# A change to a kernel

A Trainium2 kernel in Tile. Each change is traced through the code before it is run; then its result is given, and at the end why.

## The inputs

From the reference program:

~~~python
D_MODEL = 1024
BATCH = 1
SEQ = 512
DEPTH = 1
CHUNK = 64
D_BRANCH = D_MODEL // 2
D_CONV = D_BRANCH
CONV_WIDTH = 3
D_RWKV = D_BRANCH
RWKV_HEAD_DIM = 64
RWKV_HEADS = D_RWKV // RWKV_HEAD_DIM
DECAY_LORA = 64
AICL_LORA = 64
GATE_LORA = 128
MEM_LEN = 256
MEM_HEADS = 4
D_MEM = D_BRANCH
MEM_HEAD_DIM = D_MEM // MEM_HEADS
N_BRANCH = 3
D_IN_PROJ = 3 * D_CONV + 3 * D_RWKV + D_MEM
N_GROUPS = 8
EXPERTS_PER_GROUP = 8
N_EXPERTS = N_GROUPS * EXPERTS_PER_GROUP
TOP_K = 2
D_EXPERT = 512
ROUTE_BLOCK = 128
NORM_EPS = 1e-6
GN_EPS = 64e-5
kernel_name = "hybrid_conv_rwkv7_memxattn_hmoe_block"
~~~

The reference program's inputs, by name, type and shape:

~~~text
x: float32 [1, 512, 1024]
mem: float32 [1, 256, 1024]
g_mix: float32 [1, 1024]
g_mem: float32 [1, 1024]
w_in: float32 [1, 1024, 3584]
conv_w: float32 [1, 512, 3]
mu_rkv: float32 [1, 3, 512]
mu_wag: float32 [1, 3, 1024]
w_lora1: float32 [1, 1024, 64]
w_lora2: float32 [1, 64, 512]
w0: float32 [1, 512]
a_lora1: float32 [1, 1024, 64]
a_lora2: float32 [1, 64, 512]
a0: float32 [1, 512]
g_lora1: float32 [1, 1024, 128]
g_lora2: float32 [1, 128, 512]
k_k: float32 [1, 512]
k_a: float32 [1, 512]
r_k: float32 [1, 8, 64]
ln_x_w: float32 [1, 512]
ln_x_b: float32 [1, 512]
w_kv_mem: float32 [1, 1024, 1024]
w_branch: float32 [1, 3, 512, 1024]
w_gate: float32 [1, 1024, 3072]
b_gate: float32 [1, 3072]
w_o: float32 [1, 1024, 1024]
g_ffn: float32 [1, 1024]
w_router_group: float32 [1, 1024, 8]
b_router_group: float32 [1, 8]
w_router_expert: float32 [1, 1024, 64]
b_router_expert: float32 [1, 64]
w_exp_gate: float32 [1, 64, 1024, 512]
w_exp_up: float32 [1, 64, 1024, 512]
w_exp_down: float32 [1, 64, 512, 1024]
g_final: float32 [1024]
~~~

## The kernel

This version passes the check below. Parts that the changes do not touch are left out, as marked.

~~~python
from contextlib import ExitStack
from itertools import chain, islice
import concourse.bass as bass
import concourse.tile as tile
from concourse import mybir
from concourse._compat import with_exitstack
F32 = mybir.dt.float32
F32R = mybir.dt.float32r
I32 = mybir.dt.int32
U32 = mybir.dt.uint32
AF = mybir.ActivationFunctionType
OP = mybir.AluOpType
AX = mybir.AxisListType
BF = mybir.dt.bfloat16
PSUM = bass.MemoryType.PSUM
T, D, MEM = 512, 1024, 256
NT, ND = T // 128, D // 128
HD, C, NC = 64, 64, 8
DEC = 0.6065306597126334
EPS, GN_EPS = 1e-6, 64e-5
def _spans(widths):
    out, o = {}, 0
    for n, w in widths:
        out[n] = (o, o + w)
        o += w
    return out, o
_COLS = [("g_mix", 8), ("g_mem", 8), ("mu_wag", 24), ("conv_w", 12), ("mu_rkv", 12), ("w0", 4),
         ("a0", 4), ("k_k", 4), ("k_a", 4), ("r_k", 4), ("b_gate", 24), ("g_ffn", 8)]
PV, NPV = _spans(_COLS)
_CC = [("bones", 128), ("mask_e", 128), ("mask_o", 128), ("strict", 64), ("id2", 64)]
CC, NCC = _spans(_CC)
_RC = [("iota", 128), ("tri", 128), ("e64", 64), ("b16", 16)]
RC, NRC = _spans(_RC)
NG, NO = 32, 16
CAP = 64
EV, OD = slice(0, 64), slice(64, 128)
@with_exitstack
def block_kernel(ctx, tc, I, out, dbg=None):
    nc = tc.nc
    const = ctx.enter_context(tc.tile_pool(name="const", bufs=1))
    ident = const.tile([128, 128], F32, name="ident")
    sr = const.tile([128, 1], F32, name="sr")
    one = const.tile([128, 1], F32, name="one")
    nc.vector.memset(one, 1.0)
    nc.scalar.activation(sr, one, AF.Sqrt)
    def par(name, i=0, n=None):
        a, b = PV[name]
        return pv[:, a + i:(b if n is None else a + i + n)]
    def f(ap):
        return ap.bitcast(F32)
    cnt = [0]
    psum = ctx.enter_context(tc.tile_pool(name="psum", bufs=1, space=PSUM))
    pro = ctx.enter_context(ExitStack())
    keep = pro.enter_context(tc.tile_pool(name="keep", bufs=1))
    wpool = {"f": pro.enter_context(tc.tile_pool(name="wf", bufs=2))}
    def split(hi, lo, src):
        nc.scalar.activation(hi, src, AF.Copy)
        nc.vector.tensor_tensor(lo, src, f(hi), op=OP.subtract)
    def split_w(src, shape, tag="f"):
        n = 3 if tag == "f" else 2
        wh = wpool[tag].tile([128] + shape, F32R, name="wh", bufs=n)
        wl = wpool[tag].tile([128] + shape, F32R, name="wl", bufs=n)
        nc.scalar.activation(wh, src, AF.Copy)
        cnt[0] += 1
        eng = nc.gpsimd if cnt[0] % 3 else nc.vector
        eng.tensor_tensor(wl, src, f(wh), op=OP.subtract)
        return wh, wl
    def mm3(ps, wh, wl, xh, xl, nk, first=True, last=True, skip=False):
        for k in range(nk):
            for i, (w, x) in enumerate(((wh, xh), (wh, xl), (wl, xh))):
                nc.tensor.matmul(ps, w(k), x(k), start=first and k == 0 and i == 0,
                                 stop=last and k == nk - 1 and i == 2, skip_group_check=skip)
    def dense_t(ps, t, xh, xl, nk=8, tag="f", first=True, last=True, skip=False):
        for k0 in range(0, nk, 4):
            wh, wl = split_w(t[:, k0:k0 + 4], [4, 128], tag)
            mm3(ps, lambda k: wh[:, k], lambda k: wl[:, k], lambda k: xh(k0 + k), lambda k: xl(k0 + k), 4,
                first=first and k0 == 0, last=last and k0 + 4 == nk, skip=skip)
    def fetch(src, nk=8, tag="f"):
        ts = []
        for k0 in range(0, nk, 4):
            ts.append(wpool[tag].tile([128, 4, 128], F32, name="wsrc", bufs=4))
            nc.sync.dma_start(ts[-1], src[:, k0:k0 + 4])
        return ts
    def dense(ps, src, xh, xl, nk=8, tag="f", first=True, ts=None):
        for k0 in range(0, nk, 4):
            t = ts[k0 // 4] if ts else fetch(src[:, k0:k0 + 4], 4, tag)[0]
            dense_t(ps, t, lambda k: xh(k0 + k), lambda k: xl(k0 + k), 4, tag, first and k0 == 0, k0 + 4 == nk, not first)
    def acc_r(nm="pr", n=T):
        return psum.tile([128, n], F32, name=nm, bufs=2)
    pv = keep.tile([128, NPV], F32, name="pv")
    z = [keep.tile([128, T], F32, name=f"z{m}") for m in range(ND)]
    keep2 = pro.enter_context(ExitStack())
    yk = keep2.enter_context(tc.tile_pool(name="yk", bufs=1))
    yr = [yk.tile([128, T], F32, name=f"yr{k}") for k in range(4)]
    hpool = pro.enter_context(ExitStack())
    wpool["r"] = hpool.enter_context(tc.tile_pool(name="wr", bufs=2))
    big = hpool.enter_context(tc.tile_pool(name="big", bufs=1))
    hh = big.tile([128, ND, T], F32R, name="hh")
    hl = big.tile([128, ND, T], F32R, name="hl")
    H1 = lambda k: hh[:, k]
    H2 = lambda k: hl[:, k]
    def rows(xs, src, *ts):
        for t in ts:
            nc.sync.dma_start(xs[:, t], src[t * 128:(t + 1) * 128])
    def norm_t(pool, xs, n, g, th, tl):
        ss = pool.tile([128, n], F32, name="ss")
        for t in range(n):
            junk = pool.tile([128, D], F32, name="junk")
# ... lines 109 to 112 left out
            nc.scalar.activation(s, s, AF.Sqrt)
            nc.vector.tensor_scalar(xs[:, t], xs[:, t], s, None, op0=OP.mult)
        nk = 4 // n
        for k0 in range(0, ND, nk):
            ps = psum.tile([128, nk, n, 128], F32, name="pr" if k0 // nk % 2 else "pt", bufs=2)
# ... lines 118 to 124 left out
    rw = hpool.enter_context(tc.tile_pool(name="rw", bufs=1))
    cst = rw.tile([128, NCC], F32, name="cst")
    bones, mask_e, mask_o, strict, id2 = (cst[:, CC[n][0]:CC[n][1]] for n, _ in _CC)
    fil = hpool.enter_context(tc.tile_pool(name="fil", bufs=1))
    hpv = rw.tile([128, NPV], F32, name="hpv")
    def half(name, i):
        a = PV[name][0] + i
        return hpv[:, a:a + 1]
    def kept(nm, o, n=4, dt=F32R):
        return [keep.tile([128, T], dt, name=f"{nm}{k}", tag=f"y{o + k}") for k in range(n)]
    ymh, yml = kept("ymh", 0), kept("yml", 4)
    with ExitStack() as attn:
        kv = attn.enter_context(tc.tile_pool(name="kv", bufs=1))
        km = kv.tile([128, 2, 4, MEM], F32R, name="km")
        vm = kv.tile([128, 2, 2, 512], F32R, name="vm")
        with tc.tile_pool(name="xin", bufs=1) as xin, tc.tile_pool(name="mem", bufs=1) as mp:
            mh = mp.tile([128, ND, MEM], F32R, name="mh")
            ml = mp.tile([128, ND, MEM], F32R, name="ml")
            xm = mp.tile([128, 2, D], F32, name="xm")
            xs = xin.tile([128, NT, D], F32, name="xs")
# ... lines 145 to 153 left out
            for h in range(4):
                ps = acc_r("pr", MEM)
                dense(ps, I["w_k"][h], lambda k: mh[:, k], lambda k: ml[:, k], tag="r",
                      ts=wk[h] if h < 2 else None)
                split(km[:, 0, h], km[:, 1, h], ps)
            norm_t(xin, xs, NT, "g_mix", hh, hl)
            pvs = [psum.tile([128, T], F32, name=nm) for nm in ("pc", "pco")]
            for k in range(ND):
                wv = wpool["r"].tile([128, 512], F32, name="wv", tag="wsrc", bufs=4)
                nc.sync.dma_start(wv, I["w_v"][k * 128:(k + 1) * 128])
                wh, wl = split_w(wv, [512], "r")
                for m in range(2):
                    ms = slice(m * 128, (m + 1) * 128)
                    nc.tensor.matmul(pvs[m], mh[:, k, ms], wh, start=k == 0, stop=False)
                    nc.tensor.matmul(pvs[m], mh[:, k, ms], wl, start=False, stop=False)
# ... lines 169 to 171 left out
        at = attn.enter_context(tc.tile_pool(name="att", bufs=1))
        sc = 128.0 ** -0.5
        ah = at
        for h in range(4):
            q = ah.tile([128, 2, T], F32R, name="q", bufs=2)
# ... lines 177 to 179 left out
            P = ah.tile([128, NT, MEM], F32, name="P", bufs=2)
            st = ah.tile([128, 2, NT], F32, name="st", bufs=2)
            for t2 in range(2):
                ps = psum.tile([128, 2, MEM], F32, name="pt", bufs=2)
                for i in range(2):
                    ts = slice((2 * t2 + i) * 128, (2 * t2 + i + 1) * 128)
                    mm3(ps[:, i], lambda k: q[:, 0, ts], lambda k: q[:, 1, ts],
                        lambda k: km[:, 0, h], lambda k: km[:, 1, h], 1)
                s = st[:, :, 2 * t2:2 * t2 + 2]
                nc.vector.tensor_reduce(s[:, 0], ps, axis=AX.X, op=OP.max)
                nc.vector.tensor_scalar(s[:, 0], s[:, 0], -sc, None, op0=OP.mult)
                for i in range(2):
                    nc.scalar.activation(P[:, 2 * t2 + i], ps[:, i], AF.Exp, scale=sc, bias=s[:, 0, i:i + 1],
                                         accum_out=s[:, 1, i:i + 1])
                nc.vector.reciprocal(s[:, 1], s[:, 1])
                for i in range(2):
                    nc.vector.tensor_scalar(P[:, 2 * t2 + i], P[:, 2 * t2 + i], s[:, 1, i:i + 1], None, op0=OP.mult)
            PT = ah.tile([128, 2, 2, T], F32R, name="PT")
            for m in range(2):
# ... lines 199 to 202 left out
            ps = acc_r("pr")
            hs = slice(h * 128, (h + 1) * 128)
            mm3(ps, lambda k: vm[:, 0, k, hs], lambda k: vm[:, 1, k, hs], lambda k: PT[:, 0, k], lambda k: PT[:, 1, k], 2)
            split(ymh[h], yml[h], ps)
    nc.vector.tensor_scalar(hpv, pv, 0.5, None, op0=OP.mult)
    nc.scalar.dma_start(cst, I["cst"])
    tw = rw.tile([128, T], F32, name="tw")
    sgt = rw.tile([128, T], F32, name="sgt")
    w2 = rw.tile([128, 2, 512], F32, name="w2")
# ... lines 212 to 214 left out
    with tc.tile_pool(name="lora", bufs=1) as lo:
        w1 = lo.tile([128, 8, 256], F32, name="w1")
        for nm, c0, n in (("w_lora1", 0, 64), ("a_lora1", 64, 64), ("g_lora1", 128, 128)):
            nc.sync.dma_start(w1[:, :, c0:c0 + n], I[nm].rearrange("(k p) c -> p k c", p=128))
        wq = lo.tile([128, 8, 256], F32, name="wq")
# ... lines 220 to 223 left out
        nc.vector.tensor_tensor(w1, w1, wq, op=OP.subtract)
        for i in range(2):
            cs = slice(i * 128, (i + 1) * 128)
            ps = acc_r()
            dense_t(ps, wq[:, :, cs], H1, H2, tag="r")
            qs = lo.tile([128, 1 + T], F32, name="qs", bufs=2)
# ... lines 230 to 233 left out
            if i == 0:
                nc.vector.tensor_tensor(tw, ps, qs[:, 0:T], op=OP.add)
                nc.scalar.activation(tw[0:64], tw[0:64], AF.Tanh)
            else:
                nc.vector.tensor_tensor(sgt, ps, qs[:, 0:T], op=OP.add)
                nc.scalar.activation(sgt, sgt, AF.Tanh, scale=0.5)
                nc.vector.tensor_scalar(sgt, sgt, 0.5, 0.5, op0=OP.mult, op1=OP.add)
    omu = rw.tile([128, 12], F32, name="omu")
    nc.vector.tensor_scalar(omu, par("mu_rkv"), -1.0, 1.0, op0=OP.mult, op1=OP.add)
    lnw = rw.tile([128, 4, HD], F32, name="lnw")
    lnb = rw.tile([128, 4, HD], F32, name="lnb")
    for nm, t in (("ln_x_w", lnw), ("ln_x_b", lnb)):
        v = I[nm].rearrange("o (q e j c) -> o q e j c", q=2, e=2, j=2)
        for e, rows in ((1, EV), (0, OD)):
            nc.scalar.dma_start(t[rows].rearrange("p (q j) c -> p q j c", q=2),
                                v[:, :, e].to_broadcast([64, 2, 2, HD]))
    def rwkv_pass(rp, ps_):
        AR = rp.tile([128, 2, NC, 4, C], F32, name="AR")
        E2 = rp.tile([128, 2, 2, NC, 128], F32, name="E2")
        U = rp.tile([128, 2, NC, C], F32, name="U", tag="uy")
        V = rp.tile([128, 2, 64 + T + 64], F32, name="V")
        bon = rp.tile([128, 2, NC], F32, name="bon")
        nc.vector.memset(V[:, :, 0:64], 0.0)
        nc.vector.memset(V[:, :, 64 + T:], 0.0)
        for j in range(2):
            p = 2 * ps_ + j
            def two(nm):
                t = rp.tile([128, 2, T], F32, name=nm, tag="b4", bufs=4)
                return t[:, 0], t[:, 1]
            r, kx = two("rk")
            for i, dst in ((1, kx), (0, r), (2, V[:, j, 64:64 + T])):
                ps = acc_r()
                dense(ps, I["w_in"][12 + 4 * i + p], H1, H2, tag="r")
                sh = rp.tile([128, 1 + T], F32, name="sh")
# ... lines 268 to 271 left out
            sa = rp.tile([128, 2, T], F32, name="sa", tag="b4", bufs=4)
            sg, ai = sa[:, 0], sa[:, 1]
            twh = rp.tile([128, 2, T], F32R, name="twh", tag="BK")
# ... lines 275 to 284 left out
            for c in range(NC):
                cs = slice(c * C, c * C + C)
                nc.vector.tensor_tensor_scan(cum[:, cs], one.to_broadcast([128, C]), sg[:, cs], 0.0, OP.mult, OP.add)
            nc.scalar.activation(WI, cum, AF.Exp, scale=-DEC)
# ... lines 289 to 291 left out
            WE, IW = sg, cum
# ... lines 293 to 295 left out
            nc.tensor.matmul(ps, bones, sq, start=True, stop=True)
            nc.vector.tensor_scalar(sq, ps, 1e-24, None, op0=OP.max)
            nc.vector.reciprocal(sq, sq)
            nc.scalar.activation(sq, sq, AF.Sqrt)
# ... lines 300 to 304 left out
            pb = psum.tile([128, NC], F32, name="pr", bufs=2)
# ... lines 306 to 310 left out
            BK = rp.tile([128, NC, 2, C], F32, name="BK", tag="BK")
            def ch(t, rows):
                return t[rows].rearrange("p (c t) -> p c t", t=C)
            for rows, sa, sd, sr, sb, sk in ((EV, 0, 1, 2, 0, 1), (OD, 3, 2, 1, 1, 0)):
                nc.vector.scalar_tensor_tensor(AR[rows, j, :, sa], ch(kk, rows), -1.0, ch(WE, rows),
# ... lines 316 to 321 left out
            for c2 in range(NC // 2):
                cc = slice(2 * c2, 2 * c2 + 2)
                pts = [psum.tile([128, 2, 256], F32, name="pt", bufs=2) for e in range(2)]
                for i in range(2):
# ... lines 326 to 337 left out
        NB = 2 * NC
        Uf = U.rearrange("p j c t -> p (j c) t")
        Ub = rp.tile([128, 32, 32], F32, name="Ub", tag="b4", bufs=4)
        Xb = rp.tile([128, 32, 32], F32, name="Xb", tag="b4", bufs=4)
        for b in range(4):
            rows = slice(32 * b, 32 * b + 32)
            o = (b % 2) * 32
            src = Uf[rows, :, o:o + 32].rearrange("s c t -> s t c")
# ... lines 346 to 349 left out
        for s in range(31):
            n = 31 - s
            tmp = rp.tile([128, 256], F32, name="tmp")
# ... lines 353 to 356 left out
        X1 = rp.tile([128, 32, 32], F32, name="X1", tag="b4", bufs=4)
        XT = Ub
        Xt = rp.tile([128, NB, C], F32, name="Xt")
        nc.vector.transpose(XT.rearrange("p a b -> p (a b)"), Xb.rearrange("p a b -> p (a b)"))
        nc.vector.transpose(X1.rearrange("p a b -> p (a b)"), Xb.rearrange("p t k -> p k t"))
        for b in range(4):
            rows = slice(32 * b, 32 * b + 32)
            o = (b % 2) * 32
            nc.scalar.activation(Xt[rows, :, o:o + 32], XT[rows, :, 0:NB].rearrange("k t c -> k c t"), AF.Copy)
            if b % 2:
                nc.gpsimd.memset(Xt[rows, :, 0:32], 0.0)
        W2 = rp.tile([128, NB, 32], F32, name="W2", tag="b4", bufs=4)
        for e in range(2):
            r0, r1 = slice(64 * e, 64 * e + 32), slice(64 * e + 32, 64 * e + 64)
            pw = psum.tile([128, NB, 32], F32, name="pr", bufs=2)
            for c in range(NB):
                nc.tensor.matmul(pw[r1, c], Uf[r0, c, 32:64], X1[r0, :, c], start=True, stop=True)
            nc.scalar.activation(W2[r1], pw[r1], AF.Copy)
            pw = psum.tile([128, NB, 32], F32, name="pr", bufs=2)
# ... lines 376 to 378 left out
        Y = rp.tile([128, NC, 2, HD], F32, name="Y", tag="uy")
        bv = rp.tile([128, NC, 2, HD], F32, name="bv", tag="b4", bufs=4)
        RV = {}
        def window(w):
            pw = psum.tile([128, 2, 128], F32, name="pr", bufs=2)
            for j in range(2):
                nc.tensor.transpose(pw[:, j], V[:, j, 64 + w * C:64 + w * C + 128], ident)
            if w < NC - 1:
                RV[w + 1] = rp.tile([128, 2, 2, 2, HD], F32, name="RV", bufs=3)
                nc.scalar.activation(RV[w + 1][OD, :, 0], pw[OD, :, 0:64].unsqueeze(2).to_broadcast([64, 2, 2, HD]), AF.Copy)
            if w >= 0:
                nc.scalar.activation(RV[w][EV, :, 1], pw[EV, :, 64:128].unsqueeze(2).to_broadcast([64, 2, 2, HD]), AF.Copy)
                for rows, e in ((EV, 1), (OD, 0)):
                    nc.gpsimd.tensor_tensor(bv[rows, w], RV[w][rows, :, e, 0],
                                            bon[rows, :, w:w + 1].to_broadcast([64, 2, HD]), op=OP.mult)
        window(-1)
        window(0)
        for c in range(NC):
            R = RV[c]
            pch = psum.tile([128, 3, 2, 64], F32, name="pc")
            pco = psum.tile([128, 2, 64], F32, name="pco")
            RH = rp.tile([128, 2, HD], F32, name="RH")
            HE = ((0, EV, OD), (1, OD, EV))
            for e, rows, krows in HE:
                kr = slice(0, 128) if c else krows
                for j in range(2):
                    nc.tensor.matmul(pch[rows, 0, j], AR[kr, j, c, 3 * e], R[kr, j, e, 0], start=True, stop=True)
# ... lines 406 to 413 left out
            for e, rows, _ in HE:
                for j in range(2):
                    o = pco[:, j] if e else pch[:, 2, j]
                    nc.tensor.matmul(o, E2[:, j, e, c], R[:, j, e, 1], start=True, stop=c == 0)
                    if c:
# ... lines 419 to 425 left out
        st = rp.tile([128, 2, NC, 2], F32, name="st")
        Yq = rp.tile([128, NC, 2, HD], F32, name="Yq", tag="b4", bufs=4)
        bc = lambda a: a.unsqueeze(3).to_broadcast([128, NC, 2, HD])
        nc.vector.tensor_reduce(st[:, 0], Y, axis=AX.X, op=OP.add)
        nc.vector.tensor_scalar(st[:, 1], st[:, 0], 1.0 / HD, None, op0=OP.mult)
        nc.vector.tensor_tensor(Y, Y, bc(st[:, 1]), op=OP.subtract)
        nc.scalar.activation(Yq, Y, AF.Square)
# ... lines 433 to 442 left out
        sgh = rp.tile([128, 2, T], F32R, name="sgh", tag="BK")
        split(sgh[:, 0], sgh[:, 1], sgt)
        g2h, g2l = split_w(w2[:, 1, ps_ * 256:ps_ * 256 + 256], [256], "r")
        for i in range(2):
            m = 2 * ps_ + i
            ps = acc_r()
            ms = slice(i * 128, i * 128 + 128)
            mm3(ps, lambda k: g2h[:, ms], lambda k: g2l[:, ms], lambda k: sgh[:, 0], lambda k: sgh[:, 1], 1)
            nc.scalar.activation(yr[m], ps, AF.Copy)
        for hf in range(2):
            ps = psum.tile([128, 4, 2, C], F32, name="pr", bufs=2)
# ... lines 454 to 459 left out
    with tc.tile_pool(name="rp", bufs=1) as rp:
        rwkv_pass(rp, 0)
        rwkv_pass(rp, 1)
    def gate(n, m, dst):
        ps = acc_r("pf")
        dense(ps, I["w_gate"][8 * n + m], H1, H2)
        nc.scalar.activation(dst, ps, AF.Tanh, scale=0.5, bias=half("b_gate", 8 * n + m))
    def proj(n, m, yh, yl, g, first, eng=nc.gpsimd):
        ps = acc_r("pf")
        dense(ps, I["w_branch"][8 * n + m], lambda k: yh[k], lambda k: yl[k], 4)
        nc.vector.scalar_tensor_tensor(g, g, 1.0, ps, op0=OP.add, op1=OP.mult)
        if not first:
            eng.tensor_tensor(z[m], z[m], g, op=OP.add)
# ... lines 473 to 477 left out
    for ct in range(4):
        ps = acc_r("pf")
        dense(ps, I["w_in"][4 + ct], H1, H2)
        cu = fil.tile([128, T + 2], F32, name="cu")
# ... lines 482 to 486 left out
        cv = fil.tile([128, T], F32, name="cv")
        nc.vector.tensor_scalar(cv, cu[:, 0:T], par("conv_w", ct, 1), None, op0=OP.mult)
        for i in (1, 2):
            nc.vector.scalar_tensor_tensor(cv, cu[:, i:i + T], par("conv_w", 4 * i + ct, 1), cv,
# ... lines 491 to 495 left out
    for m in range(ND):
        g = fil.tile([128, T], F32, name="g", bufs=2)
# ... lines 498 to 503 left out
    late = ctx.enter_context(tc.tile_pool(name="late", bufs=1, side="right"))
    nb = late.tile([128, 65], I32, name="nb")
    gft = late.tile([128, 8], F32, name="gft")
    nc.scalar.dma_start(gft, I["g_ffn"].rearrange("o (p k) -> p (o k)", p=128))
    rc = late.tile([128, NRC], F32, name="rc")
    nc.scalar.dma_start(rc, I["rc"])
    iota, tri, e64, b16 = (rc[:, RC[n][0]:RC[n][1]] for n, _ in _RC)
    rb = late.tile([128, 72], F32, name="rb")
    nc.scalar.dma_start(rb, I["b_r"].to_broadcast([128, 72]))
    identb = late.tile([128, 128], BF, name="identb")
    nc.vector.tensor_copy(identb, ident)
    nov = late.tile([128, NO + 1], I32, name="nov")
    sl = late.tile([128, 2, NT], F32, name="sl")
    vals = late.tile([128, 2, NT, 6], BF, name="vals")
    RING = (6, 2, 1)
    ring = [ctx.enter_context(tc.tile_pool(name="ringa", bufs=1, side="right"))]
    nload = [0]
    ready = []
    def slot(shape):
        i = nload[0] % sum(RING)
        nload[0] += 1
        return ring[0 if i < RING[0] else 1 if i < RING[0] + RING[1] else 2].tile(shape, F32, name=f"w{i}")
    def wload(src, parts=1):
        w = slot([128, 4096])
        n = 4096 // parts
        ready.append(w)
        for i in range(parts):
            nc.sync.dma_start(w[:, i * n:i * n + n], src[:, i * n:i * n + n])
            yield
    def w_in_p(w, e):
        return w[e].rearrange("(p k) c -> p (k c)", p=128)
    def group_loads(g, parts=1):
        for n in ("w_exp_gate", "w_exp_up", "w_exp_down"):
            ld = [wload(w_in_p(I[n], 2 * g + a), parts) for a in range(2)]
            yield from zip(*ld) if g == NG - 1 else chain(*ld)
    def ahead(n):
        for _ in range(n):
            next(first)
    first = chain(group_loads(0, 4), group_loads(1, 4))
    yrl = [late.tile([128, T], F32R, name="yrl0", tag="acc")]
    zl = [late.tile([128, T], F32R, name="zl0", tag="l2")]
    yrh, zh = [], []
    yp = ExitStack()
    ypool = yp.enter_context(tc.tile_pool(name="yp", bufs=1))
    for k in range(4):
        if k:
            yrl.append(yk.tile([128, T], F32R, name=f"yrl{k}", tag=f"yr{k - 1}"))
        yrh.append(ypool.tile([128, T], F32R, name=f"yrh{k}"))
        split(yrh[k], yrl[k], yr[k])
    for m in range(ND):
        proj(1, m, yrh, yrl, G1[m], False, nc.vector)
        if m:
            zl.append(keep.tile([128, T], F32R, name=f"zl{m}", tag=f"z{m - 1}"))
        zh += kept("zh", m, 1)
        nc.scalar.activation(zh[m], z[m], AF.Copy, scale=0.5)
        nc.vector.scalar_tensor_tensor(zl[m], z[m], 0.5, f(zh[m]), op0=OP.mult, op1=OP.subtract)
        ahead(1)
    yp.close()
    keep2.close()
    acc = late.tile([128, NT, D], F32, name="acc", tag="acc")
    xb = ctx.enter_context(tc.tile_pool(name="xb", bufs=1, side="right"))
    xb = [xb.tile([128, NT, ND, 128], BF, name=f"xb{i}") for i in range(3)]
    tp = pro.enter_context(tc.tile_pool(name="tp", bufs=2))
    wr = tp.tile([128, ND, 72], F32, name="wr", bufs=1)
    nc.scalar.dma_start(wr, I["w_r"])
    nc.vector.tensor_tensor(wr, wr, par("g_ffn").unsqueeze(2).to_broadcast([128, ND, 72]), op=OP.mult)
    sqs = tp.tile([128, T], F32, name="sqs", bufs=1)
    lg = psum.tile([128, NT, 80], F32, name="lg", tag="pc")
    for m in range(ND):
        xs = wpool["f"].tile([128, NT, 128], F32, name="xs", tag="wsrc", bufs=4)
        nc.sync.dma_start(xs, I["x"].rearrange("(t p) d -> p t d", p=128)[:, :, m * 128:m * 128 + 128])
        ps = acc_r("pf")
        for t in range(NT):
            nc.tensor.matmul(ps[:, t * 128:(t + 1) * 128], xs[:, t], ident, is_transpose=True,
                             start=t == 0, stop=False, skip_group_check=True)
        dense(ps, I["w_o"][m], lambda k: zh[k], lambda k: zl[k], first=False)
        ahead(2)
        x2t = tp.tile([128, T], F32, name="x2t")
        nc.scalar.activation(x2t, ps, AF.Copy)
        sq = sqs if m == 0 else tp.tile([128, T], F32, name="sq")
        nc.scalar.activation(sq, ps, AF.Square)
        if m == 1:
            sr = tp.tile([128, 1], F32, name="sr", bufs=1)
            nc.scalar.activation(sr, sq[:, 0:1], AF.Sqrt)
        for t in range(NT):
            nc.tensor.matmul(lg[:, t, 0:72], x2t[:, t * 128:(t + 1) * 128], wr[:, m], start=m == 0 and t == 0,
                             stop=False, skip_group_check=True)
        if 0 < m < ND - 1:
            nc.gpsimd.tensor_tensor(sqs, sqs, sq, op=OP.add)
        if m >= ND - 2:
            s = sqs if m == ND - 2 else sq
            for t in range(NT):
                nc.tensor.matmul(lg[:, t, 72:73], s[:, t * 128:(t + 1) * 128], one, start=False,
                                 stop=m == ND - 1 and t == NT - 1, skip_group_check=True)
        pt = acc_r("pr")
        for t in range(NT):
            nc.tensor.transpose(pt[:, t * 128:(t + 1) * 128], x2t[:, t * 128:(t + 1) * 128], ident)
        nc.scalar.activation(acc[:, :, m * 128:m * 128 + 128], pt.rearrange("p (t c) -> p t c", t=NT), AF.Copy)
        ptv = pt.rearrange("p (t q k) -> p t k q", t=NT, k=ND)
        xv = [x[:, :, :, 16 * m:16 * m + 16] for x in xb]
        d = tp.tile([128, NT, ND, 16], F32, name="d", bufs=1)
        nc.scalar.activation(xv[0], ptv, AF.Copy)
        nc.vector.tensor_tensor(d, ptv, xv[0], op=OP.subtract)
        nc.scalar.activation(xv[1], d, AF.Copy)
        nc.gpsimd.tensor_tensor(xv[2], d, xv[1], op=OP.subtract)
    pro.close()
    mo = ctx.enter_context(tc.tile_pool(name="mo", bufs=1))
    lat = ExitStack()
    lp = lat.enter_context(tc.tile_pool(name="lat", bufs=1))
    ring.append(ctx.enter_context(tc.tile_pool(name="ringb", bufs=1, side="right")))
    ahead(4)
    V = nc.vector
    rs = lp.tile([128, NT], F32, name="rs")
    V.tensor_scalar(rs, lg[:, :, 72], 1.0 / D, EPS, op0=OP.mult, op1=OP.add)
    V.reciprocal(rs, rs)
    nc.scalar.activation(rs, rs, AF.Sqrt)
    L = lp.tile([128, NT, 72], F32, name="L")
    for t in range(NT):
        V.scalar_tensor_tensor(L[:, t], lg[:, t, 0:72], rs[:, t:t + 1], rb, op0=OP.mult, op1=OP.add)
    def small(nm, *shape, dt=F32):
        return lp.tile([128] + list(shape), dt, name=nm)
    def last(a, n):
        return a.unsqueeze(len(a.shape)).to_broadcast(list(a.shape) + [n])
    def top(nm, x, n):
        v = small(nm + "v", NT, 8)
        i = small(nm + "i", NT, 8, dt=U32)
        for t in range(NT):
            V.max(v[:, t], x[:, t, 0:n])
        for t in range(NT):
            V.max_index(i[:, t], v[:, t], x[:, t, 0:n])
        return v, i
    eight = iota[:, 0:8].unsqueeze(1).to_broadcast([128, NT, 8])
    gv, gi = top("g", L, 8)
    off = small("off", NT, 8)
    V.tensor_tensor(off, eight, gi[:, :, 0:1].to_broadcast([128, NT, 8]), op=OP.not_equal)
    E = small("E", NT, 64)
    V.scalar_tensor_tensor(E.rearrange("p t (g e) -> p t g e", e=8), last(off, 8), -3.0e38,
                           L[:, :, 8:72].rearrange("p t (g e) -> p t g e", e=8), op0=OP.mult, op1=OP.add)
    ev, ei = top("e", E, 64)
    O = small("O", 2, NT, 64, dt=BF)
    for i in range(2):
        V.tensor_tensor(O[:, i], iota[:, 0:64].unsqueeze(1).to_broadcast([128, NT, 64]),
                        ei[:, :, i:i + 1].to_broadcast([128, NT, 64]), op=OP.is_equal)
    A = small("A", NT, 64, dt=BF)
    V.tensor_tensor(A, O[:, 0], O[:, 1], op=OP.add)
    trib = small("trib", 128, dt=BF)
    nc.gpsimd.tensor_copy(trib, tri)
    oneb = small("oneb", 128, dt=BF)
    nc.gpsimd.memset(oneb, 1.0)
    pos = psum.tile([128, NT + 1, 64], F32, name="pos", tag="pco")
    for t in (NT, 0, 1, 2, 3):
        for u in range(min(t + 1, NT)):
            nc.tensor.matmul(pos[:, t], trib if u == t else oneb, A[:, u], start=u == 0, stop=u == min(t, NT - 1))
    comb = small("comb", 2, NT)
    eg = small("eg", NT, 8)
    V.tensor_tensor(eg, L[:, :, 0:8], gv[:, :, 0:1].to_broadcast([128, NT, 8]), op=OP.subtract)
    nc.scalar.activation(eg, eg, AF.Exp)
    p2 = small("p2", NT)
    V.tensor_tensor(p2, ev[:, :, 1], ev[:, :, 0], op=OP.subtract)
    nc.scalar.activation(p2, p2, AF.Exp)
    sg_ = small("sgs", NT)
    V.tensor_reduce(sg_, eg, axis=AX.X, op=OP.add)
    V.scalar_tensor_tensor(comb[:, 0], p2, 1.0, sg_, op0=OP.add, op1=OP.mult)
    V.reciprocal(comb[:, 0], comb[:, 0])
    V.tensor_tensor(comb[:, 1], comb[:, 0], p2, op=OP.mult)
    d = small("d", 2, NT, 2)
    V.tensor_copy(d[:, :, :, 0], comb)
    V.tensor_copy(d[:, :, :, 1], rs.unsqueeze(1).to_broadcast([128, 2, NT]))
    vv = vals.rearrange("p i t (c j) -> p i t c j", j=3)
    for j in range(3):
        V.tensor_copy(vv[:, :, :, :, j], d)
        if j < 2:
            V.tensor_tensor(d, d, vv[:, :, :, :, j], op=OP.subtract)
    ci = small("ci", 64, dt=I32)
    nc.gpsimd.memset(nb[:, 0:1], 0)
    m64 = small("m64", 1)
    nc.gpsimd.memset(m64, -float(CAP))
    ge = small("ge", 64)
    V.tensor_scalar(ci, pos[:, NT], float(127 - CAP), None, op0=OP.add)
    V.tensor_scalar(nb[:, 1:], ci, -128, None, op0=OP.bitwise_and)
    V.tensor_tensor_scan(ge, m64.to_broadcast([128, 64]), nb[:, 0:64], float(NG * 128), OP.add, OP.add)
    pe = small("pe", NT, 64)
    V.tensor_tensor(pe, pos[:, 0:NT], e64.unsqueeze(1).to_broadcast([128, NT, 64]), op=OP.add)
    sv = small("sv", NT, 64)
    V.scalar_tensor_tensor(sv, pos[:, 0:NT], float(CAP), ge.unsqueeze(1).to_broadcast([128, NT, 64]),
                           op0=OP.is_ge, op1=OP.mult)
    V.tensor_tensor(sv, sv, pe, op=OP.add)
    Os = mo.tile([128, 2, NT, 64], F32, name="Os", tag="ht")
    V.tensor_tensor(Os, O, sv.unsqueeze(1).to_broadcast([128, 2, NT, 64]), op=OP.mult)
    V.tensor_reduce(sl, Os, axis=AX.X, op=OP.add)
    lat.close()
    ring.append(ctx.enter_context(tc.tile_pool(name="ringc", bufs=1)))
    oe = late.tile([128, 2, NT, 128], BF, name="oe", tag="l2")
    iotab = iota.unsqueeze(1).to_broadcast([128, NT, 128])
    def select(at, base):
        oT = mo.tile([128, NT, 128], BF, name="oT", bufs=2)
        sg = mo.tile([128, 2, NT], F32, name="sg", bufs=2)
        V.tensor_scalar(sg, at, base, None, op0=OP.subtract)
        for i in range(2):
            V.tensor_tensor(oe[:, i], iotab, last(sg[:, i], 128), op=OP.is_equal)
        V.tensor_tensor(oT, oe[:, 0], oe[:, 1], op=OP.add)
        xgt = mo.tile([128, ND, 128], F32, name="xgt")
        for k4 in range(0, ND, 4):
            ps = psum.tile([128, 4, 128], F32, name="pt", bufs=2)
            for k in range(4):
                for t in range(NT):
                    for j, x in enumerate(xb):
                        nc.tensor.matmul(ps[:, k], x[:, t, k4 + k], oT[:, t], start=t == 0 and j == 0,
                                         stop=t == NT - 1 and j == 2)
            V.tensor_tensor(xgt[:, k4:k4 + 4], ps, last(gft[:, k4:k4 + 4], 128), op=OP.mult)
        ps = psum.tile([128, 6], F32, name="pf", bufs=2)
        for i in range(2):
            for t in range(NT):
                nc.tensor.matmul(ps, oe[:, i, t], vals[:, i, t], start=i == 0 and t == 0, stop=i == 1 and t == NT - 1)
        wr = mo.tile([128, 2], F32, name="wr", bufs=2)
        V.tensor_reduce(wr, ps.rearrange("p (c j) -> p c j", j=3), axis=AX.X, op=OP.add)
        oh = mo.tile([128, T], F32R, name="oh", bufs=2)
        ps = acc_r("pf")
        for t in range(NT):
            nc.tensor.matmul(ps[:, t * 128:(t + 1) * 128], oT[:, t], identb, start=True, stop=True)
        nc.scalar.activation(oh, ps, AF.Copy)
        return xgt, wr[:, 0:1], wr[:, 1:2], oh
    def norm(t, gfin):
        o = slot([128, D])
        s = mo.tile([128, 1], F32, name="s", bufs=4)
        nc.scalar.activation(o, acc[:, t], AF.Square, accum_out=s)
        nc.vector.tensor_scalar(s, s, 1.0 / D, EPS, op0=OP.mult, op1=OP.add)
        nc.vector.reciprocal(s, s)
        nc.scalar.activation(s, s, AF.Sqrt)
        if t < 1:
            nc.scalar.activation(o, acc[:, t], AF.Copy, scale=s)
            nc.gpsimd.tensor_tensor(o, o, gfin, op=OP.mult)
        for n in range(2):
            cs = slice(n * 512, n * 512 + 512)
            if t >= 1:
                nc.vector.scalar_tensor_tensor(o[:, cs], acc[:, t, cs], s, gfin[:, cs], op0=OP.mult, op1=OP.mult)
            nc.sync.dma_start(out[t * 128:(t + 1) * 128, cs], o[:, cs])
    def mlp(sel, wg, wu, wd, rows, gfin=None):
        xgt, wcol, rcol, oh = sel
        pg, pu = (psum.tile([128, 512], F32, name=nm) for nm in ("pc", "pco"))
        for ps, w in ((pg, wg), (pu, wu)):
            for k in range(8):
                for a, r in enumerate(rows):
                    nc.tensor.matmul(ps[r], xgt[:, k, r], w[a][:, k * 512:(k + 1) * 512],
                                     start=k == 0, stop=k == 7, skip_group_check=True)
        hid = mo.tile([128, 512], F32, name="hid")
        nc.scalar.activation(hid, pg, AF.Silu, scale=rcol)
        nc.vector.scalar_tensor_tensor(hid, pu, rcol, hid, op0=OP.mult, op1=OP.mult)
        ht = mo.tile([128, 4, 128], F32, name="ht")
        ps = psum.tile([128, 4, 128], F32, name="pt", bufs=2)
        for k in range(4):
            nc.tensor.transpose(ps[:, k], hid.rearrange("s (p k) -> s k p", k=4)[:, k], ident)
        nc.scalar.activation(ht, ps, AF.Copy)
        if gfin is not None:
            sr = mo.tile([128, 1], F32, name="sr")
            nc.scalar.activation(sr, hid[:, 0:1], AF.Square)
            nc.scalar.activation(sr, sr, AF.Sqrt)
        py = [psum.tile([128, 512], F32, name="pr", bufs=2) for n in range(2)]
        for k in range(4):
            for a, r in enumerate(rows):
                for n in range(2):
                    nc.tensor.matmul(py[n][r], ht[:, k, r], wd[a][:, k * 1024 + n * 512:k * 1024 + n * 512 + 512],
                                     start=k == 0, stop=k == 3, skip_group_check=True)
        for n in range(2):
            yh = mo.tile([128, 512], F32R, name="yh")
            yl = mo.tile([128, 512], F32R, name="yl")
            nc.scalar.activation(yh, py[n], AF.Copy, scale=wcol)
            nc.vector.scalar_tensor_tensor(yl, py[n], wcol, f(yh), op0=OP.mult, op1=OP.subtract)
            for t in range(NT):
                pm = acc_r("pf")
                nc.tensor.matmul(pm, oh[:, t * 128:(t + 1) * 128], yh, start=True, stop=False)
                nc.tensor.matmul(pm, oh[:, t * 128:(t + 1) * 128], yl, start=False, stop=True)
                a = acc[:, t, n * 512:(n + 1) * 512]
                nc.vector.tensor_tensor(a, a, pm, op=OP.add)
                if gfin is not None and n == 1:
                    norm(t, gfin)
    def overflow():
        n_over = nc.values_load(nov[0:1, NO:NO + 1], min_val=0, max_val=NO)
        at = mo.tile([128, 2, NT], F32, name="at")
        V.tensor_scalar(at, sl, 128.0 * NG, None, op0=OP.subtract)
        with tc.For_i(0, n_over, 1):
            e = nc.values_load(nov[0:1, 0:1], engines=[mybir.EngineType.SP], min_val=0, max_val=63)
            for n in ("w_exp_gate", "w_exp_up", "w_exp_down"):
                for _ in wload(I[n][bass.ds(e, 1)].rearrange("o (p k) c -> p (o k c)", p=128)):
                    pass
            mlp(select(at, 0.0), *[[w] for w in ready[6:]], (slice(0, 128),))
            del ready[6:]
            nload[0] -= 3
            V.tensor_scalar(at, at, 128.0, None, op0=OP.subtract)
            sh = mo.tile([128, NO], I32, name="sh")
            V.tensor_copy(sh[:, 0:NO - 1], nov[:, 1:NO])
            V.tensor_copy(nov[:, 0:NO - 1], sh[:, 0:NO - 1])
    HALF = (slice(0, 64), slice(64, 128))
    for g in range(NG):
        loads = () if g == 0 else first if g == 1 else group_loads(g, 4 if g == NG - 1 else 1)
        if g == NG // 2:
            for _ in loads:
                pass
            overflow()
        for _ in loads:
            pass
        if g == NG - 1:
            gfin = slot([128, D])
            nc.sync.dma_start(gfin, I["g_final"].unsqueeze(0).to_broadcast([128, D]))
        w, ready[:6] = ready[:6], []
        mlp(select(sl, 128.0 * g), w[0:2], w[2:4], w[4:6], HALF, gfin if g == NG - 1 else None)
        if g == 0:
            bs = mo.tile([128, 65], F32, name="bs", tag="oh", bufs=2)
            nof = mo.tile([128, NO + 1], F32, name="nof")
            V.tensor_tensor_scan(bs, one.to_broadcast([128, 65]), nb, 0.0, OP.mult, OP.add)
            V.tensor_scalar(bs, bs, 1.0 / 128, None, op0=OP.mult)
            for h in range(0, NO, 8):
                be = mo.tile([128, 8, 64], F32, name="be", tag="yl")
                V.tensor_tensor(be, bs[:, 1:65].unsqueeze(1).to_broadcast([128, 8, 64]), last(b16[:, h:h + 8], 64), op=OP.is_le)
                V.tensor_reduce(nof[:, h:h + 8], be, axis=AX.X, op=OP.add)
            V.tensor_scalar(nof[:, 0:NO], nof[:, 0:NO], 63.0, None, op0=OP.min)
            V.tensor_copy(nof[:, NO:NO + 1], bs[:, 64:65])
            V.tensor_copy(nov, nof)
def _tiles(w):
    import numpy as np
    k, n = w.shape[0] // 128, w.shape[1] // 128
    return np.ascontiguousarray(w.reshape(k, 128, n, 128).transpose(2, 1, 0, 3))
def _pack(inp):
    import numpy as np
    def nat(v):
        return v.reshape(-1, 128).T
    def pair(v):
        return v.reshape(-1, 2, 2, 2, 64).transpose(0, 1, 3, 2, 4).reshape(-1, 128).T
    cols = {
        "g_mix": nat(inp["g_mix"]), "g_mem": nat(inp["g_mem"]), "mu_wag": nat(inp["mu_wag"]),
        "conv_w": nat(inp["conv_w"].reshape(512, 3).T), "mu_rkv": pair(inp["mu_rkv"].reshape(3, 512)),
        "b_gate": nat(inp["b_gate"]), "g_ffn": nat(inp["g_ffn"]),
    }
    for n in ("w0", "a0", "k_k", "k_a", "r_k"):
        cols[n] = pair(inp[n].reshape(1, 512))
    return np.ascontiguousarray(np.concatenate([cols[n] for n, _ in _COLS], axis=1))
def _consts():
    import numpy as np
    p = np.arange(128)
    t = np.arange(64)
    s = (p % 64)[:, None]
    incl = (s <= t).astype(np.float32)
    one = np.ones((128, 64), np.float32)
    rows = {
        "iota": p, "e64": 64 * t, "b16": np.arange(16),
    }
    c = {n: np.broadcast_to(v.astype(np.float32), (128, len(v))) for n, v in rows.items()}
    c["tri"] = (p[:, None] < p[None]).astype(np.float32)
    c |= {
        "bones": ((p // 64)[:, None] == (p // 64)[None]).astype(np.float32),
        "mask_e": np.concatenate([one, incl], 1),
        "mask_o": np.concatenate([incl, one], 1),
        "strict": (s < t).astype(np.float32),
        "id2": (s == t).astype(np.float32),
    }
    return [np.ascontiguousarray(np.concatenate([c[n] for n, _ in cols], axis=1)) for cols in (_CC, _RC)]
_WHOLE = ("x", "mem", "w_lora1", "w_lora2", "a_lora1", "a_lora2", "g_lora1", "g_lora2", "ln_x_w", "ln_x_b", "g_ffn",
          "w_exp_gate", "w_exp_up", "w_exp_down")
def host_arrays(inputs):
    import numpy as np
    a = {n: np.asarray(v) for n, v in inputs.items()}
    r = {"pv": _pack(a)}
    r["cst"], r["rc"] = _consts()
    r["ident"] = np.eye(128, dtype=np.float32)
    w = a["w_in"][0]
    rkv = w[:, 1536:3072].reshape(1024, 3, 2, 2, 2, 64).transpose(0, 1, 2, 4, 3, 5).reshape(1024, 1536)
    r["w_in"] = _tiles(np.concatenate([w[:, :1536], rkv, w[:, 3072:]], axis=1))
    r["w_gate"] = _tiles(a["w_gate"][0])
    r["w_branch"] = np.concatenate([_tiles(b) for b in a["w_branch"][0]], axis=0)
    r["w_o"] = _tiles(a["w_o"][0])
    r["w_k"] = _tiles(a["w_kv_mem"][0][:, :512])
    r["w_v"] = np.ascontiguousarray(a["w_kv_mem"][0][:, 512:])
    for n in _WHOLE:
        r[n] = np.ascontiguousarray(a[n] if n in ("ln_x_w", "ln_x_b", "g_ffn") else a[n][0])
    r["w_r"] = np.ascontiguousarray(
        np.concatenate([a["w_router_group"][0], a["w_router_expert"][0]], axis=1).reshape(8, 128, 72).transpose(1, 0, 2))
    r["b_r"] = np.concatenate([a["b_router_group"], a["b_router_expert"]], axis=1)
    r["g_final"] = a["g_final"]
    return r
def kernel(**inputs):
    import concourse.bacc as bacc
    from concourse.bass_utils import run_bass_kernel_spmd
    nc = bacc.Bacc("TRN2", target_bir_lowering=False, num_devices=1)
    arrays, aps = {}, {}
    for n, a in host_arrays(inputs).items():
        arrays[f"in_{n}_dram"] = a
        aps[n] = nc.dram_tensor(f"in_{n}_dram", a.shape, mybir.dt.from_np(a.dtype), kind="ExternalInput").ap()
    out = nc.dram_tensor("out_0_dram", (1, T, D), F32, kind="ExternalOutput").ap()
    with tile.TileContext(nc) as tc:
        block_kernel(tc, aps, out[0])
    r = run_bass_kernel_spmd(nc, [arrays], core_ids=[0])
    return r.results[0]["out_0_dram"]
~~~

## The check

Each version is built for the chip and then run in the instruction-level simulator with its race detector on. The run must end, and the outputs must be finite and agree with the reference within bounds. A version can fail by a data race, a semaphore race, a deadlock, NaN or inf, wrong values, a read of memory that it has not written, or a refusal by the build. The simulator fills memory that was never written with NaN and refuses most reads of bytes that still belong to an earlier tile. Tile gives a tile its slot at its first write; tiles of one tag take their slots in the order in which the code first writes them, while other ready work may be reordered; a deadlock over slots is found when the kernel is built.

## Change 1, to the kernel above

~~~diff
--- before.py
+++ after.py
@@ -711,6 +711,8 @@
                         nc.tensor.matmul(ps[:, k], x[:, t, k4 + k], oT[:, t], start=t == 0 and j == 0,
                                          stop=t == NT - 1 and j == 2)
             V.tensor_tensor(xgt[:, k4:k4 + 4], ps, last(gft[:, k4:k4 + 4], 128), op=OP.mult)
+            if k4 == 0:
+                yield
         ps = psum.tile([128, 6], F32, name="pf", bufs=2)
         for i in range(2):
             for t in range(NT):
@@ -722,7 +724,7 @@
         for t in range(NT):
             nc.tensor.matmul(ps[:, t * 128:(t + 1) * 128], oT[:, t], identb, start=True, stop=True)
         nc.scalar.activation(oh, ps, AF.Copy)
-        return xgt, wr[:, 0:1], wr[:, 1:2], oh
+        yield xgt, wr[:, 0:1], wr[:, 1:2], oh
     def norm(t, gfin):
         o = slot([128, D])
         s = mo.tile([128, 1], F32, name="s", bufs=4)
@@ -738,7 +740,7 @@
             if t >= 1:
                 nc.vector.scalar_tensor_tensor(o[:, cs], acc[:, t, cs], s, gfin[:, cs], op0=OP.mult, op1=OP.mult)
             nc.sync.dma_start(out[t * 128:(t + 1) * 128, cs], o[:, cs])
-    def mlp(sel, wg, wu, wd, rows, gfin=None):
+    def mlp(sel, wg, wu, wd, rows, gfin=None, ahead=iter(())):
         xgt, wcol, rcol, oh = sel
         pg, pu = (psum.tile([128, 512], F32, name=nm) for nm in ("pc", "pco"))
         for ps, w in ((pg, wg), (pu, wu)):
@@ -746,6 +748,7 @@
                 for a, r in enumerate(rows):
                     nc.tensor.matmul(ps[r], xgt[:, k, r], w[a][:, k * 512:(k + 1) * 512],
                                      start=k == 0, stop=k == 7, skip_group_check=True)
+        next(ahead, None)
         hid = mo.tile([128, 512], F32, name="hid")
         nc.scalar.activation(hid, pg, AF.Silu, scale=rcol)
         nc.vector.scalar_tensor_tensor(hid, pu, rcol, hid, op0=OP.mult, op1=OP.mult)
@@ -754,6 +757,7 @@
         for k in range(4):
             nc.tensor.transpose(ps[:, k], hid.rearrange("s (p k) -> s k p", k=4)[:, k], ident)
         nc.scalar.activation(ht, ps, AF.Copy)
+        sel = next(ahead, None)
         if gfin is not None:
             sr = mo.tile([128, 1], F32, name="sr")
             nc.scalar.activation(sr, hid[:, 0:1], AF.Square)
@@ -777,6 +781,7 @@
                 nc.vector.tensor_tensor(a, a, pm, op=OP.add)
                 if gfin is not None and n == 1:
                     norm(t, gfin)
+        return sel
     def overflow():
         n_over = nc.values_load(nov[0:1, NO:NO + 1], min_val=0, max_val=NO)
         at = mo.tile([128, 2, NT], F32, name="at")
@@ -786,7 +791,7 @@
             for n in ("w_exp_gate", "w_exp_up", "w_exp_down"):
                 for _ in wload(I[n][bass.ds(e, 1)].rearrange("o (p k) c -> p (o k c)", p=128)):
                     pass
-            mlp(select(at, 0.0), *[[w] for w in ready[6:]], (slice(0, 128),))
+            mlp(list(select(at, 0.0))[1], *[[w] for w in ready[6:]], (slice(0, 128),))
             del ready[6:]
             nload[0] -= 3
             V.tensor_scalar(at, at, 128.0, None, op0=OP.subtract)
@@ -794,6 +799,7 @@
             V.tensor_copy(sh[:, 0:NO - 1], nov[:, 1:NO])
             V.tensor_copy(nov[:, 0:NO - 1], sh[:, 0:NO - 1])
     HALF = (slice(0, 64), slice(64, 128))
+    sel = None
     for g in range(NG):
         loads = () if g == 0 else first if g == 1 else group_loads(g, 4 if g == NG - 1 else 1)
         if g == NG // 2:
@@ -806,7 +812,10 @@
             gfin = slot([128, D])
             nc.sync.dma_start(gfin, I["g_final"].unsqueeze(0).to_broadcast([128, D]))
         w, ready[:6] = ready[:6], []
-        mlp(select(sl, 128.0 * g), w[0:2], w[2:4], w[4:6], HALF, gfin if g == NG - 1 else None)
+        if sel is None:
+            sel = list(select(sl, 128.0 * g))[1]
+        sel = mlp(sel, w[0:2], w[2:4], w[4:6], HALF, gfin if g == NG - 1 else None,
+                  iter(()) if g + 1 in (NG // 2, NG) else select(sl, 128.0 * (g + 1)))
         if g == 0:
             bs = mo.tile([128, 65], F32, name="bs", tag="oh", bufs=2)
             nof = mo.tile([128, NO + 1], F32, name="nof")
~~~

### Trace

1. The diff, hunk by hunk.
 - `select` yields once after the `k4 == 0` pass. It touches tags `oT`, `sg`, `xgt`, `pt` and the tile `oe`.
 - `return xgt, ...` becomes `yield xgt, ...`, so `select` is a generator with two yields.
 - `mlp` gains `ahead=iter(())`.
 - After the gate/up matmuls, `next(ahead, None)` emits the first half of the next selection.
 - After `ht` is copied, `sel = next(ahead, None)` emits the second half: `pt`, `pf` twice, `wr`, `oh`.
 - `mlp` returns `sel`.
 - `overflow` and the group loop take `list(select(...))[1]`; the loop carries `sel` from one trip to the next.

2. Generator values. `yield` stands under `if k4 == 0` in `range(0, 8, 4)`, so it runs once, with None; the second yield gives the four-tuple. The list is `[None, tuple]` and `[1]` is the tuple. In `mlp` the first `next` throws away None and the second returns the tuple. The shared default `iter(())` is always exhausted, so it gives None on every call. The parameter `ahead` hides the outer function `ahead`, but `mlp` and `norm` do not call that function.

3. Loop by hand.
 - g=0: `sel` is None, so a whole selection is emitted at base 0. `mlp` gets `select(sl, 128.0)`.
 - g=1 uses that tuple and prepares base 256; g=2 prepares 384.
 - g=15: g+1 = 16 = `NG // 2`, so the iterator is empty and `sel` becomes None.
 - g=16: overflow runs with no selection held, then base 2048 is selected whole.
 - g=17 and g=18 use 2176 and 2304, and g=18 prepares 2432.
 - g=31 receives an empty iterator and ends.
 The base is evaluated when the generator is made, so no late-bound `g` is used. Every group has its own base.

4. `xgt` has one slot. Is it overwritten while group g still needs it? Its readers are `nc.tensor.matmul(ps[r], xgt[:, k, r], ...)`, all emitted before `next(ahead, None)`. The new tile's first write, `V.tensor_tensor(xgt[:, k4:k4 + 4], ...)`, therefore needs only the release that follows earlier matmuls. The second half writes columns 4 to 7 of the same new tile. Its readers are in the next `mlp`, whose own first `next` comes after them. One slot is enough.

5. `oe` is one tile made outside `select`. The first half of g+1 writes `oe[:, i]`. The readers for g, `nc.tensor.matmul(ps, oe[:, i, t], vals[:, i, t], ...)`, were emitted in the second half of g, within `mlp(g-1)` or in the whole selection before `mlp(g)`. Between the halves of one selection nothing else writes `oe`: the middle of `mlp` has only hid, the transposes and ht. Tracked dependencies order the vector write after the PE reads.

6. `oT`, `sg` and `wr` each have two slots. `oT(g+1)` is written when `oT(g)` has already had its last read, the `identb` matmul. `wr(g)` is still needed by `scale=wcol` and the `yl` line when `wr(g+1)` is written. These are two live tiles in two slots. `wr(g+2)` comes in `mlp(g+1)`, after all reads of `wr(g)`. That fits.

7. `oh` has two slots and also holds `bs` (`tag="oh", bufs=2`). First-write order is now oh0, oh1, bs, oh2, oh3. Call the slots A and B. oh0 takes A. oh1 takes B in `mlp(0)`, while oh0 still feeds `pm`. bs comes after `mlp(0)`, when oh0 has had its last read, so it takes A. oh2 is written within `mlp(1)`, before the `pm` matmuls that read oh1. Does oh2 wait on oh1?
 - If slots were handed out in strict alternation, oh2 would want B, which is held by oh1 until later matmuls: a cycle on VectorE/PE order is not needed even, the slot alone could wait.
 - Slot allocation takes from a pool of free slots, not a fixed turn. bs has its last read at `V.tensor_copy(nof[:, NO:NO + 1], bs[:, 64:65])`, emitted before `mlp(1)`, so A is free and oh2 takes A.
 - oh3 in `mlp(2)` then takes B, since oh1 ended in `mlp(1)`.
 This closes, resting on the free pool.

8. The other side of g=0: bs, be, nof and nov run while selection 1 is held. Does anything there need a held tile's slot? `be` uses tag `yl`, whose last tile was read in `mlp(0)`; `nof` has its own tag; bs has slot A. None waits on a reader in `mlp(1)`.

9. PSUM. `pt` has two banks, and the order is now the k4=0 tile, the transposes of hid, then the k4=4 tile. Each is written and read out before the third's first write is emitted. The k4=0 tile's reader waits on the old `xgt`, whose matmuls are earlier and need only weights already queued. `pf` gets the 6-column tile, the 512-column tile for oh, then eight `pm` tiles; the first two are read by `wr` and `oh`, both with free slots. `pc` and `pco` stay with gate and up, which `select` does not touch. `pr` is taken later by `py`. No two live tiles share a bank, and each accumulation group still begins with `start`. Per the Trainium skill's PSUM page, a first matmul clears the bits of its bank on the quadrants it writes, so interleaving in separate banks leaves partial sums intact.

10. Does interleaving cut through a PE accumulation? The first `next` follows the last `stop=k == 7` matmul of `pu`; the second follows the copy to ht. Neither stands within a group. The operands are unchanged in engine, dtype and shape: VectorE reads one PSUM tensor, and the other input, `gft`, is in SBUF.

11. The overflow loop. Would a tile be held across `tc.For_i`? At g=15 the iterator is empty, so `xgt`, `oh` and `wr` all end in `mlp(15)`. Inside the loop the whole selection precedes `mlp`, and `mlp` has no `ahead`. Its emitted instructions are the former ones.

12. Ring and last group. `slot` and `nload` are not called in `select`, so weight slots keep their order; `ready[:6]` is taken before `mlp` as before. At g=31 `norm` runs with no selection pending. No tile has grown and no tag is new, so space is the same.

13. Weighing. Each early write needs only releases by instructions emitted before it, and the arithmetic is unchanged. The riskiest access is oh2's first write beside live oh1 after bs. It is closed by bs ending at `V.tensor_copy(nof[:, NO:NO + 1], bs[:, 64:65])` and slots coming from the free pool. The remaining doubt is a slot deadlock there. The forecast is a pass.

Verdict before the run: it passes the check (chance of passing: 87 in 100).

### Result

The version passed the check.

## Why change 1 passed

A near version deadlocked:

~~~text
DeadlockException: Deadlock detected!
Tile xgt_9767 (needed by I-9733, BassTileLoopBlock from kernel.py::789) is waiting for a slot of tag 'xgt' (without tag= or offset=, a tile's tag is its name) of pool 'mo' (bufs=1); all of that tag's slots are held by xgt_9518.
Tile w6_10201 (needed by I-10202, InstDMACopy from kernel.py::531) is waiting for a slot of tag 'w6' (without tag= or offset=, a tile's tag is its name) of pool 'ringb' (bufs=1); all of that tag's slots are held by w6_9705.
[cut]
~~~

From that version to this one:

~~~diff
--- before.py
+++ after.py
@@ -800,5 +800,5 @@
             V.tensor_copy(nov[:, 0:NO - 1], sh[:, 0:NO - 1])
     HALF = (slice(0, 64), slice(64, 128))
-    sel = list(select(sl, 0.0))[1]
+    sel = None
     for g in range(NG):
         loads = () if g == 0 else first if g == 1 else group_loads(g, 4 if g == NG - 1 else 1)
@@ -813,6 +813,8 @@
             nc.sync.dma_start(gfin, I["g_final"].unsqueeze(0).to_broadcast([128, D]))
         w, ready[:6] = ready[:6], []
+        if sel is None:
+            sel = list(select(sl, 128.0 * g))[1]
         sel = mlp(sel, w[0:2], w[2:4], w[4:6], HALF, gfin if g == NG - 1 else None,
-                  select(sl, 128.0 * (g + 1)) if g < NG - 1 else iter(()))
+                  iter(()) if g + 1 in (NG // 2, NG) else select(sl, 128.0 * (g + 1)))
         if g == 0:
             bs = mo.tile([128, 65], F32, name="bs", tag="oh", bufs=2)
~~~

The place most easily broken is the handover at `g + 1 == NG // 2`. A selection prepared inside `mlp` holds the only `xgt` slot (`xgt = mo.tile([128, ND, 128], F32, name="xgt")` in a `bufs=1` pool) until the gate/up matmuls of the next `mlp` have read it. Between `mlp` for g=15 and `mlp` for g=16 stands `overflow()`, whose loop emits its own `select(at, 0.0)` and needs that slot.

The near version passed `select(sl, 128.0 * (g + 1)) if g < NG - 1`, so at g=15 it prepared group 16 and kept its `xgt` across the loop. The message agrees: `xgt_9767`, needed by a `BassTileLoopBlock`, waits on `xgt_9518`. The holder is likely group 16's selection, whose readers come after the loop. The `w6` line is likely a consequence: group 16's weights are loaded before `overflow()`, and group 17's load of `w6` waits for `mlp(16)`.

Here `iter(()) if g + 1 in (NG // 2, NG)` leaves nothing held, and `if sel is None` selects group 16 after the loop.

The rule comes from the code and the message: a tile in a one-slot tag may not stay live across a loop block that allocates that tag, if its readers come later and cannot be reordered ahead of the block. At the other handovers no other `xgt` is written between preparation and use.

On a chip. No chip run of this version is shown, and a pass in the simulator leaves that open.

The trace in hindsight. The forecast was right. Step 11 decided it, with step 3: the iterator is empty at g=15, so no `xgt`, `oh` or `wr` crosses `tc.For_i`. Step 13 named `oh2` beside `oh1` as the riskiest access, while the near run broke at `xgt` before the loop, a place step 11 had closed. The pass settles the doubt left in step 7 for this build: `oh2` obtains a slot after `bs` without deadlock. Step 7 rested on slots coming from a free pool, a language rule. No deciding step rested on left-out lines.

To carry over. When work of the next loop trip is moved into the current one, list the one-slot tiles it leaves live at each trip boundary, and check whether a loop block emitted there allocates the same tag.
